# A change to a kernel

A Trainium2 kernel in raw Bass. Each change is traced through the code before it is run; then its result is given, and at the end why.

## The inputs

From the reference program:

~~~python
D_MODEL = 2048
BATCH = 1
SEQ = 256
DEPTH = 2
CHUNK = 64
N_META = 16
ROPE_THETA = 500000.0
NORM_EPS = 1e-5
N_A_LAYERS = DEPTH // 2
N_B_LAYERS = DEPTH - N_A_LAYERS
A_HEADS = 8
A_HEAD_DIM = D_MODEL // (2 * A_HEADS)
A_ROT = A_HEAD_DIM // 4
A_QBLOCK = 128
B_HEAD_DIM = 64
B_Q_HEADS = D_MODEL // B_HEAD_DIM
B_KV_HEADS = 4
B_GROUP = B_Q_HEADS // B_KV_HEADS
B_ROT = B_HEAD_DIM // 4
WINDOW = 128
WINDOW_CHUNKS = WINDOW // CHUNK
DEPTH_2 = 1
Q_BLOCK = 128
SB_HEAD_DIM = 128
SB_WIDTH = D_MODEL // 4
SB_HEADS = SB_WIDTH // SB_HEAD_DIM
FOX_HEAD_DIM = 128
FOX_WIDTH = D_MODEL // 4
FOX_HEADS = FOX_WIDTH // FOX_HEAD_DIM
RWKV_HEAD_DIM = 64
RWKV_WIDTH = D_MODEL // 2
RWKV_HEADS = RWKV_WIDTH // RWKV_HEAD_DIM
DECAY_LORA = 64
AAA_LORA = 64
GATE_LORA = 160
RWKV_IN = 3 * RWKV_WIDTH + DECAY_LORA + AAA_LORA + GATE_LORA
N_BRANCHES = 3
N_IN = 3 * SB_WIDTH + 3 * FOX_WIDTH + FOX_HEADS + RWKV_IN + N_BRANCHES * D_MODEL
D_FF = 4 * D_MODEL
RMS_EPS = 1e-6
def setup_inputs(seed=0):
    out = dict(first_inputs(seed))
    for name, value in second_inputs(seed + 1).items():
        if name != "x":
            out[name + "_2"] = value
    return out
def setup_inputs(seed=0):
    import zlib
    import numpy as np
    out = dict(_drawn_inputs(seed))
    spreads = {}
    factors = {'a_lambda_k2': 3.162,
     'a_subln': 4.431,
     'kv_norm': 8.0,
     'b_norm': 8.0,
     'b_sinks': 8.0,
     'rwkv_k_k_2': 51.884,
     'rwkv_ln_w_2': 2.737,
     'rwkv_ln_b_2': 25.241}
    for name, (base, spread) in spreads.items():
        noise = np.random.default_rng([zlib.crc32(name.encode()), seed]).standard_normal(out[name].shape)
        drawn = base * np.exp(spread * noise) if base else spread * noise
        out[name] = jnp.asarray(drawn.astype(out[name].dtype))
    for name, factor in factors.items():
        out[name] = (out[name] * factor).astype(out[name].dtype)
    return out
~~~

## The kernel

This version passes the check below. Parts that the changes do not touch are left out, as marked.

~~~python
from contextlib import ExitStack
import concourse.bass as bass
import numpy as np
from concourse import mybir
ALU = mybir.AluOpType
ACT = mybir.ActivationFunctionType
F32 = mybir.dt.float32
F32R = mybir.dt.float32r
AX = mybir.AxisListType
D = 2048
SEQ = 256
META = 16
NT = SEQ + META
KT = D // 128
CHUNK = 64
# ... lines 16 to 24 left out
SCALE_B = 64 ** -0.5
# ... lines 26 to 36 left out
    at, n = {}, 0
    for name, size in sizes:
        at[name] = (n, n + size)
# ... lines 40 to 45 left out
LEVELS = (1, 2, 4, 8, 16, 32)
C_AT, C_N = columns([("ident", 128), ("ones", 128), ("hones", 128), ("tri", 128), ("after", 128),
# ... lines 48 to 53 left out
        self.sem, self.per = sem, len(names)
# ... lines 55 to 57 left out
    def step(self, name):
        self.now += 1
        if self.at_[name] != self.now:
            raise ValueError(f"step {name} out of order, at {self.now}")
        self.now %= self.per
        return 1
    def at(self, name, i=0):
        return self.at_[name] + self.per * i
# ... lines 66 to 77 left out
def build(nc, w, x, params, consts, lora, rows, out, spill):
    with ExitStack() as ctx:
# ... lines 80 to 85 left out
        C = sb("C", [128, C_N])
# ... lines 87 to 103 left out
        ps = ctx.enter_context(nc.psum_tensor("ps", [128, 8, 512], F32))
# ... lines 105 to 127 left out
        def phase(name, **steps):
            return {e: Steps(sem(f"{name}_{e}"), s.split()) for e, s in steps.items()}
# ... lines 130 to 187 left out
        def opening(pe, phase_name, acc, rh, rl, n, split, t=0):
            q = FIRST[phase_name] + t
            pe.wait_ge(hi_done, q + 1)
            for kts in (range(12), range(12, KT)):
                for kt in kts:
                    if kt % split.size == 0:
                        pe.wait_ge(split.V.sem, split.V.at(f"l{kt // split.size}"))
# ... lines 195 to 202 left out
        def opening_two(pe, phase_name, accs, rh, rl, n, split):
            for kts in (range(12), range(12, KT)):
                for t, acc in enumerate(accs):
                    q = FIRST[phase_name] + t
                    pe.wait_ge(hi_done, q + 1)
                    for kt in kts:
                        if t == 0 and kt % split.size == 0:
                            pe.wait_ge(split.V.sem, split.V.at(f"l{kt // split.size}"))
# ... lines 211 to 219 left out
        def opening_by_quarter(pe, phase_name, accs, rh, rl, n, split):
# ... lines 221 to 236 left out
            for k in range(2):
                pe.wait_ge(split.V.sem, split.V.at(f"l{k}"))
# ... lines 239 to 242 left out
            pe.wait_ge(split.V.sem, split.V.at("l2"))
# ... lines 244 to 247 left out
            pe.wait_ge(split.V.sem, split.V.at("l3"))
# ... lines 249 to 492 left out
        class Product:
# ... lines 494 to 497 left out
            def high(self, eng, t, quarters):
# ... lines 499 to 501 left out
                for k in quarters:
                    eng.wait_ge(self.split.V.sem, self.split.V.at(f"l{k}"))
# ... lines 504 to 518 left out
            def ends_two(self, eng):
                eng.wait_ge(SB["v"].sem, SB["v"].at("gate", STEPS_B - 1))
# ... lines 521 to 526 left out
            def pe(self, eng):
                def body(i):
                    for t in range(8):
# ... lines 530 to 540 left out
                        if first(i, t, self.split) and self.split.size == 4:
                            opening(eng, self.units, ps[:, 0, :], *self.rhs, self.n, self.split).then_inc(tile_done, 1)
# ... lines 543 to 648 left out
        def start_dve(dve):
# ... lines 650 to 678 left out
            for name, ready, o, i_ in (("a0", (A.sem, A.at("q1")), q[:, 0], q[:, 1]),
                                       ("a1", (A.sem, A.at("q3")), q[:, 2], q[:, 3]),
                                       ("a2", (V.sem, V.at("a1")), q[:, 0], q[:, 2]),
# ... lines 682 to 721 left out
        def attn_a_pe(pe):
            A, T, V = SA["a"], SA["t"], SA["v"]
            p0, p1, pm = fa["p0"], fa["p1"], fa["pm"]
# ... lines 725 to 804 left out
                ins = nc.tensor.transpose(ps[0:META, 3, 128 * d:128 * d + 128], fa["vT"][:, d, 256:NT], c("ident"))
            ins\
                .then_inc(T.sem, T.step("vt"))
        def attn_a_act(act):
            A, T, V = SA["a"], SA["t"], SA["v"]
            for i in range(HEADS_A):
# ... lines 811 to 847 left out
                act.wait_ge(V.sem, V.at("nb", i))
# ... lines 849 to 862 left out
                nc.scalar.activation(fa["ga"][:, 0, :], ps[:, 0, 0:NT], ACT.Silu)\
                    .then_inc(A.sem, A.step("g0"))
# ... lines 865 to 888 left out
        def attn_a_dve(dve):
            A, T, V = SA["a"], SA["t"], SA["v"]
            swap = [(r + 16) % 32 for r in range(32)]
            p0, p1, pm = fa["p0"], fa["p1"], fa["pm"]
# ... lines 893 to 920 left out
            def gate(i, d):
# ... lines 922 to 924 left out
            for i in range(HEADS_A):
# ... lines 926 to 940 left out
                nc.vector.tensor_tensor(st[:, A_NB:A_NB + 6], st[:, A_MX:A_MX + 6], st[:, A_NS:A_NS + 6], ALU.mult)\
                    .then_inc(V.sem, V.step("nb"))
# ... lines 943 to 951 left out
                nc.vector.reciprocal(st[:, A_RR:A_RR + 6], st[:, A_RS:A_RS + 6])\
                    .then_inc(V.sem, V.step("rr"))
                dve.wait_ge(V.sem, V.at("rr", i))
# ... lines 955 to 1009 left out
        a_out = Product("a_out", "a_out", (hh, hl), NT, xT, add=True, split=split_ao, after="kv")
# ... lines 1011 to 1013 left out
        YB = phase("gain_b", a="y0 y1 y2 y3")["a"]
        split_b = Split("split_b", og, (hh, hl), SEQ)
        split_bo = Split("split_bo", og, (gh, gl), SEQ)
        SK = phase("kv", a="c0 c1 k10 m10 k11 m11", t="vt",
                   v="rs cosr sinr shuf rsin rcos radd k00 m00 k01 m01 v2 v3 neg0 neg1 neg2 neg3 neg4 ns v table")
        STEPS_B = 4 * GROUPS_B
        SQ = phase("b_q", a="q", v="rcos shuf rsin radd")
        SB = phase("attn_b", a="e0 e1 e2 e3 es wx g", t="sc wt pv",
                   v="ma mb nb sn den rr p0 p1 p2 p3 w2 gate o")
        f2 = carve([("pair", 2 * KT * NT), ("rs", NT), ("cosr", NT), ("sinr", NT), ("kd", 4, NT), ("v2", 5, 256), ("q", 2, 256), ("sh", 256), ("xc", 256),
                    ("p0", 6, 64), ("p1", 10, 64), ("wx", 512), ("w2", 512), ("gb", 2, 256), ("stb", 32), ("ns", 32),
                    ("kv", 4, NT), ("ksh", 2, NT)])
        B_MX, B_NB, B_SN, B_RS, B_RR = 0, 8, 12, 16, 20
        def kv_pe(pe):
            early = early_kv.V
            for t in range(4):
                acc = ps[:, t, :]
                if t >= 2:
                    tile(pe, "kv", t, 0, 0, [(acc, kh, kl, ALL)], NT).then_inc(tile_done, 1)
# ... lines 1033 to 1042 left out
        def kd_copy(eng_copy, steps, h, e):
            to = f2["kd"][64 * h:64 * h + 64].rearrange("p (a b) n -> p a b n", b=2)[:, :, e, :]
            of = f2["kv"][64 * e:64 * e + 64, 0:2, :]
            eng_copy(to[:, :, META:NT], of[:, :, 0:SEQ]).then_inc(steps.sem, steps.step(f"k{h}{e}"))
            eng_copy(to[:, :, 0:META], of[:, :, SEQ:NT]).then_inc(steps.sem, steps.step(f"m{h}{e}"))
# ... lines 1048 to 1121 left out
        def attn_b_pe(pe):
            A, T, V = SB["a"], SB["t"], SB["v"]
            q, kd, v2, p0, p1 = f2["q"], f2["kd"], f2["v2"], f2["p0"], f2["p1"]
            wx, w2 = f2["wx"], f2["w2"]
            def quad(o, lhsT, rhs, start=True, stop=True):
                return nc.tensor.matmul(o, lhsT, rhs, start=start, stop=stop, skip_group_check=True)
# ... lines 1128 to 1131 left out
            for s in range(STEPS_B):
# ... lines 1133 to 1149 left out
                if s:
                    pe.wait_ge(V.sem, V.at("gate", s - 1))
# ... lines 1152 to 1156 left out
                pe.wait_ge(V.sem, V.at("p3", s))
# ... lines 1158 to 1163 left out
                for b in (3, 4):
                    turn(ps[:, 7, 128 * b - 384:128 * b - 256], p1, b)
                turn(ps[:, 7, 256:384], p0, 0)
                turn(ps[:, 7, 384:512], p1, 0)\
# ... lines 1168 to 1175 left out
                pe.wait_ge(V.sem, V.at("w2", s))
                if s:
                    pe.wait_ge(V.sem, V.at("o", s - 1))
                for cross, b, w_, at in ((1, 0, w2, 384), (0, 0, w2, 256), (1, 1, wx, 128), (0, 1, wx, 0),
                                         (1, 2, wx, 384), (0, 2, wx, 256), (1, 3, w2, 0), (1, 4, w2, 128)):
                    for a in range(2):
                        h_, r_ = (slice(64 * x, 64 * x + 64) for x in (a, a ^ cross))
                        ins = quad(ps[h_, 4 + cross, 0:128], v2[r_, b, 64 * g:64 * g + 64], w_[r_, at:at + 128],
# ... lines 1184 to 1186 left out
        def attn_b_act(act):
            A, T, V = SB["a"], SB["t"], SB["v"]
            stb = f2["stb"]
            def query(s):
                n = 0 if s == 0 else 2 * s - 1
                act.wait_ge(tile_done, done("b", n))
                nc.scalar.activation(f2["q"][:, s % 2, :], ps[:, 0, 0:256], ACT.Copy)\
                    .then_inc(SQ["a"].sem, SQ["a"].step("q"))
                round_weights(act, "b", n + 2)
            query(0)
            for s in range(STEPS_B):
                ends = s == STEPS_B - 1
                act.wait_ge(V.sem, V.at("sn", s))
                if s:
                    act.wait_ge(T.sem, T.at("wt", s - 1))
                for k in range(4):
                    o = (f2["p0"] if k < 2 else f2["p1"]).rearrange("p (b a) n -> p b a n", a=2)[:, :, (0, 1, 1, 0)[k], :]
                    i_ = ps[:, 2 + k % 2, 0:192] if k < 2 else ps[:, k, 192:512]
                    i_ = i_.rearrange("p (b n) -> p b n", n=64)
                    nc.scalar.activation(o, i_, ACT.Exp, bias=stb[:, B_NB + k:B_NB + k + 1], scale=SCALE_B,
                                         accum_out=stb[:, B_RS + k:B_RS + k + 1])\
                        .then_inc(A.sem, A.step(f"e{k}"))
                nc.scalar.activation(stb[:, B_SN:B_SN + 4], stb[:, B_SN:B_SN + 4], ACT.Exp)\
                    .then_inc(A.sem, A.step("es"))
                if not ends:
                    query(s + 1)
                if s in (5, 9, 13):
                    split_bo.quarter_act(act, SB["v"], SB["v"].at("o", s - 2), s // 4 - 1)
                act.wait_ge(T.sem, T.at("wt", s))
                nc.scalar.activation(f2["wx"], ps[:, 6, :], ACT.Copy)\
                    .then_inc(A.sem, A.step("wx"))
                n = 2 + 2 * s - ends
                act.wait_ge(V.sem, V.at("gate", s))
# ... lines 1220 to 1224 left out
        def attn_b_dve(dve):
            A, T, V = SB["a"], SB["t"], SB["v"]
            stb, p0, p1 = f2["stb"], f2["p0"], f2["p1"]
# ... lines 1228 to 1247 left out
            flat = ps[:, 4:7, :].rearrange("p a b -> p (a b)")
            nc.vector.tensor_copy(f2["v2"].rearrange("p a b -> p (a b)"), flat[:, 0:1280])\
                .then_inc(SK["v"].sem, SK["v"].step("v"))
            dve.wait_ge(SK["v"].sem, SK["v"].at("v"))
            nc.vector.tensor_copy(ps[:, 5, 256:512], f2["sinr"][:, 0:256])\
                .then_inc(SK["v"].sem, SK["v"].step("table"))
            dve.wait_ge(SK["v"].sem, SK["v"].at("table"))
            for s in range(STEPS_B):
                at = P_AT["sinks"][0] + 2 * s
                sink = P[:, at:at + 2].unsqueeze(1).to_broadcast([128, 2, 2])
                neg_sink = f2["ns"][:, 2 * s:2 * s + 2].unsqueeze(1).to_broadcast([128, 2, 2])
                def s4(k):
                    return stb[:, k:k + 4].rearrange("p (a b) -> p a b", a=2)
                dve.wait_ge(T.sem, T.at("sc", s))
                nc.vector.tensor_reduce(stb[:, 0:2], ps[:, 2:4, 0:192], AX.X, ALU.max)\
                    .then_inc(V.sem, V.step("ma"))
                nc.vector.tensor_reduce(stb[:, 2:4], ps[:, 2:4, 192:512], AX.X, ALU.max)\
                    .then_inc(V.sem, V.step("mb"))
                dve.wait_ge(V.sem, V.at("mb", s))
                nc.vector.scalar_tensor_tensor(out=s4(B_NB), in0=s4(B_MX), scalar=-SCALE_B, in1=neg_sink,
                                               op0=ALU.mult, op1=ALU.min)\
                    .then_inc(V.sem, V.step("nb"))
                dve.wait_ge(V.sem, V.at("nb", s))
                nc.vector.tensor_tensor(s4(B_SN), sink, s4(B_NB), ALU.add)\
                    .then_inc(V.sem, V.step("sn"))
                dve.wait_ge(A.sem, A.at("es", s))
                nc.vector.tensor_tensor(stb[:, B_RR:B_RR + 4], stb[:, B_RS:B_RS + 4], stb[:, B_SN:B_SN + 4], ALU.add)\
                    .then_inc(V.sem, V.step("den"))
                dve.wait_ge(V.sem, V.at("den", s))
                nc.vector.reciprocal(stb[:, B_RR:B_RR + 4], stb[:, B_RR:B_RR + 4])\
                    .then_inc(V.sem, V.step("rr"))
                dve.wait_ge(V.sem, V.at("rr", s))
                for k in range(4):
                    w_ = (p0 if k < 2 else p1).rearrange("p (b a) n -> p b a n", a=2)[:, :, (0, 1, 1, 0)[k], :]
                    nc.vector.tensor_scalar(w_, w_, stb[:, B_RR + k:B_RR + k + 1], None, ALU.mult)\
# ... lines 1283 to 1286 left out
                nc.vector.tensor_copy(f2["w2"], ps[:, 7, :])\
                    .then_inc(V.sem, V.step("w2"))
                dve.wait_ge(tile_done, done("b", 2 + 2 * s - (s == STEPS_B - 1)))
                nc.vector.tensor_tensor(f2["gb"][:, s % 2, :], ps[:, 1, 0:256], f2["rs"][:, 0:256], ALU.mult)\
                    .then_inc(V.sem, V.step("gate"))
# ... lines 1292 to 1299 left out
        b_out = Product("b_out", "b_out", (gh, gl), SEQ, xT, add=True, split=split_bo, after="zz")
        two = TwoNorms("two", ("fin", "mix_pre"), SEQ, b_out.blocks(),
                       carve([("pairs", 2 * PAIR), ("sq", 2, 2 * SEQ), ("sum", 2 * SEQ), ("gain", KT), ("col", 4), ("rs", SEQ)]))
        NCH = SEQ // CHUNK
        VALUES = (8, 9, 10, 11, 23, 24, 25, 26)
        SZ = phase("zz", a=" ".join(f"z{t}" for t in range(3, 33) if t not in VALUES))["a"]
        SLZ = phase("land_z", v="om l0 l1 l2 l3 l4 l5")["v"]
        SS = phase("rw_small", a="tanh sig0 sig2 sig1", v=" ".join(f"d{k} n{k} m{k}" for k in range(3)))
        fr = carve([("pair_y", KT * SEQ), ("gc", 6, 256), ("aq", 8, 128), ("bx", 8, 64), ("cx", 8, 64), ("LT", 8, 64),
# ... lines 1309 to 1317 left out
        tmp = {n: og[:, 2 * k:2 * k + 2, 0:256] for k, n in enumerate("r k v kk".split())}
# ... lines 1319 to 1432 left out
        def zz_act(act):
# ... lines 1434 to 1458 left out
            act.dma_start(fr["lw"], lora[:, 0:2, :]).then_inc(lora_in, 16)
# ... lines 1460 to 1486 left out
            mask = c("not_after").unsqueeze(1).to_broadcast([128, 4, 128])
# ... lines 1488 to 1512 left out
            S = SS["a"]
# ... lines 1514 to 1525 left out
            act.wait_ge(V.sem, V.at("nb"))
# ... lines 1527 to 1541 left out
        def zz_dve(dve):
            A, T, V, Q = ST["a"], ST["t"], ST["v"], SS["v"]
            flat = "p a b -> p (a b)"
# ... lines 1545 to 1547 left out
            dve.wait_ge(two.V.sem, two.V.at("z2"))
# ... lines 1549 to 1555 left out
            after = c("after").unsqueeze(1).to_broadcast([128, 4, 128])
# ... lines 1557 to 1590 left out
            mask = c("future").unsqueeze(1).to_broadcast([128, 4, 128])
# ... lines 1592 to 1606 left out
            nc.vector.tensor_scalar(st[:, F_NB:F_NB + 8], st[:, F_MX:F_MX + 8], -1.0, None, ALU.mult)\
                .then_inc(V.sem, V.step("nb"))
            dve.wait_ge(A.sem, A.at("x7"))
            nc.vector.reciprocal(st[:, F_RR:F_RR + 8], st[:, F_RS:F_RS + 8])\
                .then_inc(V.sem, V.step("rr"))
            dve.wait_ge(V.sem, V.at("rr"))
# ... lines 1613 to 1621 left out
            def landed(t):
                p_, q = (t - 27) // 3, (t - 27) % 3
                o = tmp["rkv"[q]][:, p_, 1:256]
# ... lines 1625 to 1631 left out
            nc.vector.tensor_tensor(yl[:, 4:8, :], ybank, yh[:, 4:8, :].bitcast(F32), ALU.subtract)\
                .then_inc(V.sem, V.step("yb"))
            for t in (30, 31, 32):
                landed(t)
        lv = LEVELS[1:]
        ROUNDS = RW_TILES // 2
        NB = 2 * NCH
# ... lines 1639 to 1650 stand in the diff
        SF = phase("fill", a="f0 f1 f2 f3 f4 g4 f5 f6 f7 f8 f9 f10 f11 f12 f13 f14 f15 g15")["a"]
        SL = phase("land", v="l5 l6 l7 l8 l9 l10")["v"]
        SHB = phase("first_half", t="b4 b15")["t"]
        SKN = phase("key_norm", v="max rec kkn")["v"]
# ... lines 1655 to 1657 left out
        Xv = {"M": (fr["M"], fr["cx"])}
# ... lines 1659 to 1664 left out
        def in_pairs(x):
            return x.rearrange("p (a n) t -> p a (n t)", a=2)
# ... lines 1667 to 1684 left out
        def fill(pe, i, parts):
            for part in parts:
                t, k = part // 6, part % 6
                q = FIRST["rounds"] + 16 * i + t
                slot = q % 2
                if k == 0:
                    pe.wait_ge(hi_done, q + 1)
                    freed(pe, i, t)
                if t in (4, 15):
                    if k == 0:
                        pe.wait_ge(ST["v"].sem, ST["v"].at("yb"))
                    if k == 3:
                        pe.wait_ge(SF.sem, SF.at(("f3", "f14")[t == 15], i))
                    ob, piece = k // 3, k % 3
                    o = ps[:, 6 + ob, :]
                    if piece < 2:
                        at = 256 * piece
                        for kt in range(4 * piece, 4 * piece + 4):
                            nc.tensor.matmul(o[:, at:at + 256], wh[:, slot, 8 * ob + kt, :], yh[:, kt, :],
                                             start=(kt == 0), stop=False, skip_group_check=True)
                            nc.tensor.matmul(o[:, at:at + 256], wh[:, slot, 8 * ob + kt, :], yl[:, kt, :],
                                             start=False, stop=False, skip_group_check=True)
                    else:
                        pe.wait_ge(lo_done, 2 * q + ob + 1)
                        for kt in range(8):
                            at = 256 * (kt // 4)
                            ins = nc.tensor.matmul(o[:, at:at + 256], wl[:, slot, 8 * ob + kt, :], yh[:, kt, :],
                                                   start=False, stop=(kt % 4 == 3), skip_group_check=True)
                        if ob == 0:
                            ins.then_inc(SHB.sem, SHB.step(f"b{t}"))
                        else:
                            ins.then_inc(tile_done, 1)
                    continue
                acc = ps[:, bank(t), 0:SEQ]
                if k < 4:
                    for kt in range(4 * k, 4 * k + 4):
                        mm(acc, wh[:, slot, kt, :], hh[:, kt, 0:SEQ], start=(kt == 0), stop=False)
                        mm(acc, wh[:, slot, kt, :], hl[:, kt, 0:SEQ], start=False, stop=False)
                else:
                    pe.wait_ge(lo_done, 2 * q + k - 3)
                    for kt in range(8 * (k - 4), 8 * (k - 4) + 8):
                        ins = mm(acc, wl[:, slot, kt, :], hh[:, kt, 0:SEQ], start=False, stop=(kt == 15))
                    if k == 5:
                        ins.then_inc(tile_done, 1)
# ... lines 1729 to 1742 left out
        def gate_out(act, i, t):
# ... lines 1744 to 1755 left out
            else:
                z_, p_ = LAND[t]
                if t == 5:
                    act.wait_ge(SW["v"].sem, SW["v"].at("rkk", i))
                if t == 7:
                    act.wait_ge(SW["v"].sem, SW["v"].at("bonus", i))
# ... lines 1762 to 1794 left out
        def rwkv_pe(pe):
            A, T, V, HA, HT, HV = SW["a"], SW["t"], SW["v"], SH["a"], SH["t"], SH["v"]
            aq, bx, cx, S, lw = fr["aq"], fr["bx"], fr["cx"], fr["S"], fr["lw"]
            X, Y, T1 = fr["X"], fr["Y"], tmp["enc"].rearrange("p a (n t) -> p (a n) t", t=CHUNK)
            id64, cent = c("id64"), c("cent")
            def quad(o, lhsT, rhs, start=True, stop=True):
                return nc.tensor.matmul(o, lhsT, rhs, start=start, stop=stop, skip_group_check=True)
            cells = [(b, p_, NCH * p_ + b, halves()[r], halves()[r ^ p_])
                     for b in range(NCH) for p_ in range(2) for r in range(2)]
            def norm_kk(i):
                pe.wait_ge(HA.sem, HA.at("sqk", i))
                mm(ps[:, 3, :], c("hones"), fr["CA"].rearrange("p a b -> p (a b)"))\
# ... lines 1807 to 1826 left out
            for i in range(ROUNDS):
                if i == 0:
                    fill(pe, i, range(0, 10))
                    norm_kk(0)
                    fill(pe, i, range(10, 36))
                else:
                    fill(pe, i, range(0, 36))
                pe.wait_ge(V.sem, V.at("c", i))
# ... lines 1835 to 1846 stand in the diff
                        ins = quad(ps[h_, 4 + p_, 256:512], c("ones")[r_, 0:64], tmp["enc"][r_, p_, :])
                ins\
                    .then_inc(T.sem, T.step("bon"))
                fill(pe, i, range(36, 42))
                pe.wait_ge(V.sem, V.at("yb2", i))
                for at, src in ((0, bx), (256, cx)):
                    for b, p_, k, r_, h_ in cells:
                        quad(ps[h_, p_, at + 64 * b:at + 64 * b + 64], src[r_, k, :], id64[r_, :])
                for b, p_, k, r_, h_ in cells:
                    ins = quad(ps[h_, 2 + p_, 64 * b:64 * b + 64], tmp["v"][r_, p_, CHUNK * b:CHUNK * b + CHUNK],
                               cent[r_, :])
                ins\
                    .then_inc(T.sem, T.step("tr"))
# ... lines 1860 to 1885 stand in the diff
                def ahead_r(n):
                    for at, p_, k, r_, h_ in chunk[n]:
                        ins = quad(ps[r_, 4 + p_, 0:64], fr["CA"][h_, k, :], fr["vT"][h_, k, :], stop=(n == 0))
                    return ins
                def ahead_y(n):
                    for at, p_, k, r_, h_ in chunk[n]:
                        quad(ps[r_, p_, 64 * n:64 * n + 64], fr["vT"][h_, k, :], fr["CQ"][h_, k, :], start=(n == 0),
                             stop=False)
                ahead_r(0)\
                    .then_inc(T.sem, T.step("R0"))
                ahead_y(0)
                for n in range(NCH):
                    two, y_ = chunk[n], slice(64 * n, 64 * n + 64)
                    if n:
                        pe.wait_ge(V.sem, V.at(f"P{n - 1}", i))
                        for at, p_, k, r_, h_ in two:
                            quad(ps[r_, 4 + p_, 0:64], aq[r_, k, 0:64], S[r_, at:at + 64], start=False)
                        for at, p_, k, r_, h_ in two:
                            ins = quad(ps[r_, p_, y_], S[r_, at:at + 64], aq[r_, k, 64:128], start=False, stop=False)
                        ins\
                            .then_inc(T.sem, T.step(f"R{n}"))
                    fill(pe, i, range(68 + 4 * n, 70 + 4 * n))
                    pe.wait_ge(V.sem, V.at(f"R{n}", i))
                    for at, p_, k, r_, h_ in two:
                        ins = quad(ps[h_, 4 + p_, 64:128], Y[r_, k, :], fr["R"][r_, at:at + 64])
                    ins\
                        .then_inc(T.sem, T.step(f"U{n}"))
                    if n < NCH - 1:
# ... lines 1914 to 1924 stand in the diff
                        .then_inc(T.sem, T.step(f"y{n}"))
                    fill(pe, i, range(70 + 4 * n, 72 + 4 * n))
                fill(pe, i, range(84, 86))
# ... lines 1928 to 1931 left out
                mm(ps[:, 4, :], c("hones"), tmp["t1"].rearrange("p a b -> p (a b)"))\
                    .then_inc(T.sem, T.step("var"))
                fill(pe, i, range(86, 88))
                if i < ROUNDS - 1:
                    norm_kk(i + 1)
                fill(pe, i, range(88, 96))
        def rwkv_act(act):
            A, T, V, HA, HT, HV = SW["a"], SW["t"], SW["v"], SH["a"], SH["t"], SH["v"]
            flat = "p a b -> p (a b)"
            def decays(i):
                act.wait_ge(V.sem, V.at("cb", i))
                nc.scalar.activation(ps[:, 0, :], tmp["t1"].rearrange(flat), ACT.Exp, scale=-DECAY)\
                    .then_inc(A.sem, A.step("ea"))
                act.wait_ge(A.sem, A.at("g", i))
                nc.scalar.activation(ps[:, 5, :], tmp["ec"].rearrange(flat), ACT.Exp, scale=-DECAY)\
                    .then_inc(A.sem, A.step("ec"))
                nc.scalar.activation(ps[:, 2, :], tmp["ec"].rearrange(flat), ACT.Exp, scale=DECAY)\
                    .then_inc(A.sem, A.step("enc"))
                ends = tmp["ec"][:, :, CHUNK - 1:SEQ:CHUNK]
                act.wait_ge(A.sem, A.at("enc", i))
                nc.scalar.activation(ends, ends, ACT.Exp, scale=-DECAY)\
                    .then_inc(A.sem, A.step("end"))
# ... lines 1954 to 1961 left out
            for i in range(ROUNDS):
# ... lines 1963 to 1973 left out
                if i < ROUNDS - 1:
                    act.dma_start(fr["lw"], lora[:, 2 * i + 2:2 * i + 4, :]).then_inc(lora_in, 16)
# ... lines 1976 to 1979 left out
                for p_ in range(2):
                    nc.scalar.activation(tmp["g"][:, p_, :], low_g(i)[:, p_, :], ACT.Copy)\
                        .then_inc(A.sem, A.step(("g0", "g")[p_]))
# ... lines 1983 to 1991 left out
                nc.scalar.activation(in_pairs(fr["vT"]), ps[:, 2:4, 0:256], ACT.Copy)\
                    .then_inc(A.sem, A.step("vT"))
                nc.scalar.activation(in_pairs(fr["bT"]), ps[:, 0:2, 0:256], ACT.Copy, scale=-1.0)\
                    .then_inc(A.sem, A.step("bT"))
                nc.scalar.activation(in_pairs(fr["cT"]), ps[:, 0:2, 256:512], ACT.Copy)\
# ... lines 1997 to 2005 stand in the diff
                        take(act, i, 9)
                    if k == 4:
                        take(act, i, 10)
                for n in range(NCH):
                    act.wait_ge(T.sem, T.at(f"U{n}", i))
                    nc.scalar.activation(fr["U"].rearrange("p (a b) -> p a b", a=2), ps[:, 4:6, 64:128], ACT.Copy)\
# ... lines 2012 to 2019 left out
                nc.scalar.activation(tmp["t1"], tmp["enc"], ACT.Square)\
# ... lines 2021 to 2035 left out
        def rwkv_dve(dve):
            A, T, V, HA, HT, HV = SW["a"], SW["t"], SW["v"], SH["a"], SH["t"], SH["v"]
            aq, bx, cx, S = fr["aq"], fr["bx"], fr["cx"], fr["S"]
            flat = "p a b -> p (a b)"
            r, k, v, kk, ec, enc, t1 = (tmp[n] for n in "r k v kk ec enc t1".split())
            g, bon = tmp["g"], tmp["bon"]
            def mask(name):
                return c(name).unsqueeze(1).to_broadcast([128, NB, 64])
            def mask4(name):
                return c(name).unsqueeze(1).unsqueeze(1).to_broadcast([128, 2, NCH, 64])
            def blocks(x):
                return x.rearrange("p a (n t) -> p a n t", t=CHUNK)
            def of(x):
                return x.rearrange("p (a n) t -> p a n t", a=2)
# ... lines 2050 to 2068 left out
            for i in range(ROUNDS):
                dve.wait_ge(A.sem, A.at("w1", i))
                nc.vector.tensor_tensor_scan(ec.rearrange(flat), c("reset"), ps[:, 0, :], 0.0, ALU.mult, ALU.add)\
                    .then_inc(V.sem, V.step("cum"))
                dve.wait_ge(V.sem, V.at("cum", i))
                if i:
                    dve.wait_ge(V.sem, V.at("gy", i - 1))
                nc.vector.tensor_tensor(t1.rearrange(flat), ec.rearrange(flat), ps[:, 0, :], ALU.subtract)\
                    .then_inc(V.sem, V.step("cb"))
# ... lines 2078 to 2081 left out
                dve.wait_ge(A.sem, A.at("a1", i))
# ... lines 2083 to 2086 left out
                dve.wait_ge(V.sem, V.at("am1", i))
                nc.vector.scalar_tensor_tensor(out=k, in0=pair(4), scalar=1.0, in1=k, op0=ALU.add, op1=ALU.mult)\
                    .then_inc(V.sem, V.step("k2"))
                dve.wait_ge(A.sem, A.at("ea", i))
# ... lines 2091 to 2093 left out
                dve.wait_ge(A.sem, A.at("ec", i))
# ... lines 2095 to 2097 left out
                nc.vector.tensor_tensor(kk, kk, pair(1), ALU.mult)\
                    .then_inc(V.sem, V.step("ka"))
                dve.wait_ge(A.sem, A.at("enc", i))
                dve.wait_ge(V.sem, V.at("ka", i))
# ... lines 2102 to 2110 left out
                dve.wait_ge(V.sem, V.at("rk1", i))
                nc.vector.tensor_tensor(enc, pair(5), k, ALU.mult)\
                    .then_inc(V.sem, V.step("rkk"))
# ... lines 2114 to 2117 left out
                nc.vector.tensor_tensor(fr["LT"], lt[:, :, 0:64], mask("strict"), ALU.mult)\
                    .then_inc(V.sem, V.step("LT"))
                nc.vector.scalar_tensor_tensor(out=fr["BQ"], in0=lt[:, :, 64:128], scalar=-1.0, in1=mask("incl"),
                                               op0=ALU.mult, op1=ALU.mult)\
                    .then_inc(V.sem, V.step("BQ"))
                nc.vector.tensor_tensor(fr["CA"], cc[:, :, 0:64], mask("strict"), ALU.mult)\
                    .then_inc(V.sem, V.step("CA"))
                nc.vector.tensor_tensor(fr["CQ"], cc[:, :, 64:128], mask("incl"), ALU.mult)\
                    .then_inc(V.sem, V.step("CQ"))
                first_y = (lt[:, 0:4, 0:64], lt[:, 4:8, 0:64])
                across = tuple(zip(halves(), reversed(halves())))
                def mask_y(p_, name):
                    nc.vector.tensor_tensor(first_y[p_], first_y[p_], mask("lev1")[:, 0:4, :], ALU.mult)\
                        .then_inc(V.sem, V.step(name))
                    dve.wait_ge(V.sem, V.at(name, i))
                dve.wait_ge(V.sem, V.at("LT", i))
                mask_y(0, "ya0")
                nc.vector.tensor_tensor(fr["Y"][:, 0:4, :], mask("id64")[:, 0:4, :], first_y[0], ALU.subtract)\
                    .then_inc(V.sem, V.step("ya1"))
                mask_y(1, "yb0")
# ... lines 2138 to 2143 stand in the diff
                for (r_, h_), name in zip(across, ("bonus1", "bonus")):
# ... lines 2145 to 2168 stand in the diff
                    for (r_, h_), name in zip(across, "zY"):
# ... lines 2170 to 2177 stand in the diff
                for n in range(NCH):
                    dve.wait_ge(T.sem, T.at(f"R{n}", i))
                    nc.vector.tensor_copy(fr["R"].rearrange("p (a b) -> p a b", a=2), ps[:, 4:6, 0:64])\
                        .then_inc(V.sem, V.step(f"R{n}"))
                    if n == NCH - 1:
                        break
                    dve.wait_ge(T.sem, T.at(f"y{n}", i))
                    end = ec[:, :, CHUNK * (n + 1) - 1:CHUNK * (n + 1)].to_broadcast([128, 2, 64])
                    S3 = S.rearrange("p (a b) -> p a b", a=2)
                    if n == 0:
                        nc.vector.tensor_tensor(S3, ps[:, 2:4, 0:64], end, ALU.mult)\
                            .then_inc(V.sem, V.step("P0"))
                    else:
# ... lines 2191 to 2193 left out
                        nc.vector.tensor_tensor(S3, ps[:, 2:4, 0:64], end, ALU.mult)\
                            .then_inc(V.sem, V.step(f"P{n}"))
                dve.wait_ge(T.sem, T.at(f"y{NCH - 1}", i))
                nc.vector.tensor_copy(enc, ps[:, 0:2, 0:256])\
# ... lines 2198 to 2205 left out
                nc.vector.tensor_tensor(pair(4), enc, pair(4), ALU.mult)\
# ... lines 2207 to 2425 left out
                    act.wait_ge(V.sem, V.at("both"))
# ... lines 2427 to 2453 left out
            nc.vector.tensor_tensor(fx["both"], P[:, a:a + KT], P[:, b:b + KT], ALU.mult)\
                .then_inc(V.sem, V.step("both"))
# ... lines 2456 to 2683 left out
        def _(sp):
# ... lines 2685 to 2696 left out
            sp.dma_start(C[:, :], consts).then_inc(cp_in, 16)
# ... lines 2698 to 2789 left out
def constants():
# ... lines 2791 to 2797 left out
    own, half = row % 64, col[:, 0:64]
# ... lines 2799 to 2946 left out
~~~

## The check

Each version is built for the chip and then run in the instruction-level simulator with its race detector on. The run must end, and the outputs must be finite and agree with the reference within bounds. A version can fail by a data race, a semaphore race, a deadlock, NaN or inf, wrong values, a read of memory that it has not written, or a refusal by the build. The simulator fills memory that was never written with NaN and refuses most reads of bytes that still belong to an earlier tile.

## Change 1, to the kernel above

~~~diff
--- before.py
+++ after.py
@@ -1639,12 +1639,13 @@
         SH = phase("rw_head", v="kk0 kk1", a="sqk nrm", t="kk")
         SLR = phase("low_rank", t="lora")["t"]
         SW = phase("rwkv",
-                   a="w0 w1 a0 a1 g0 g ea ec enc end vT bT cT " + " ".join(f"t1_{b}" for b in lv)
+                   a="w0 w1 a0 a1 g0 g ea ec enc end vT bT cT"
                      + " " + " ".join(f"U{n}" for n in range(NCH)) + " sqy root",
                    t="grams bon tr " + " ".join(f"T{b} dY{b}" for b in lv)
                      + " " + " ".join(f"R{n} U{n} y{n}" for n in range(NCH)) + " var",
-                   v="cum cb am0 am1 k2 a q ka b c rk0 rk1 rkk LT BQ CA CQ ya0 ya1 yb0 yb1 yb2 bonus0 bonus1 bonus x0 x1 M2 "
-                     "M4 X2 y2 z2 Y2 M8 X4 y4 z4 Y4 M16 X8 y8 z8 Y8 M32 X16 y16 z16 Y16 y32 z32 Y32 "
+                   v="cum cb am0 am1 k2 a q ka b c rk0 rk1 rkk LT BQ CA CQ ya0 ya1 yb0 yb1 yb2 xa1 xb1 X1 bonus0 bonus1 bonus M2 "
+                     "M4 masks t1_2 y2 z2 Y2 xa2 xb2 X2 M8 t1_4 y4 z4 Y4 xa4 xb4 X4 M16 t1_8 y8 z8 Y8 xa8 xb8 X8 M32 t1_16 "
+                     "y16 z16 Y16 xa16 xb16 X16 t1_32 y32 z32 Y32 "
                      + " ".join(f"R{n} S{n} P{n}" if 0 < n < NCH - 1 else (f"R{n} P{n}" if n == 0 else f"R{n}")
                                 for n in range(NCH))
                      + " ys grec gn gl0 gl1 gb gy")
@@ -1835,12 +1836,10 @@
                 for b, p_, k, r_, h_ in cells:
                     quad(ps[h_, p_, 128 * b:128 * b + 128], bx[r_, k, :], aq[r_, k, :])
                 for b, p_, k, r_, h_ in cells:
-                    quad(ps[h_, 2 + p_, 128 * b:128 * b + 128], cx[r_, k, :], aq[r_, k, :])
-                pe.wait_ge(V.sem, V.at("rkk", i))
-                for b, p_, k, r_, h_ in cells:
-                    ins = quad(ps[h_, 4 + p_, 64 * b:64 * b + 64], aq[r_, k, 0:64], bx[r_, k, :])
+                    ins = quad(ps[h_, 2 + p_, 128 * b:128 * b + 128], cx[r_, k, :], aq[r_, k, :])
                 ins\
                     .then_inc(T.sem, T.step("grams"))
+                pe.wait_ge(V.sem, V.at("rkk", i))
                 for p_ in range(2):
                     for r in range(2):
                         r_, h_ = halves()[r], halves()[r ^ p_]
@@ -1860,26 +1859,20 @@
                 fill(pe, i, range(42, 48))
                 for step, l in enumerate(lv):
                     pe.wait_ge(V.sem, V.at(f"M{l}", i))
-                    if step:
-                        pe.wait_ge(V.sem, V.at(f"X{lv[step - 1]}", i))
+                    pe.wait_ge(V.sem, V.at(f"X{lv[step - 1] if step else 1}", i))
                     M = Xv["M"][step % 2]
                     for b, p_, k, r_, h_ in cells:
                         ins = quad(ps[r_, 4 + p_, 64 * b:64 * b + 64], M[h_, k, :], X[h_, k, :])
                     ins\
                         .then_inc(T.sem, T.step(f"T{l}"))
-                    fill(pe, i, range(48 + 4 * step, 50 + 4 * step))
-                    pe.wait_ge(A.sem, A.at(f"t1_{l}", i))
-                    pe.wait_ge(V.sem, V.at(f"Y{lv[step - 1]}" if step else "yb2", i))
-                    for b in range(NCH):
-                        own = cells[4 * b:4 * b + 4]
-                        for b, p_, k, r_, h_ in own:
-                            if l != lv[-1]:
-                                quad(ps[h_, 4 + p_, 256 + 64 * b:320 + 64 * b], Y[r_, k, :], T1[r_, k, :])
-                        for b, p_, k, r_, h_ in own:
-                            ins = quad(ps[h_, 3 - p_, 64 * b:64 * b + 64], T1[r_, k, :], Y[r_, k, :])
+                    split = (50 if l == lv[-1] else 49) + 4 * step
+                    fill(pe, i, range(48 + 4 * step, split))
+                    pe.wait_ge(V.sem, V.at(f"t1_{l}", i))
+                    for b, p_, k, r_, h_ in cells:
+                        ins = quad(ps[h_, 3 - p_, 64 * b:64 * b + 64], T1[r_, k, :], Y[r_, k, :])
                     ins\
                         .then_inc(T.sem, T.step(f"dY{l}"))
-                    fill(pe, i, range(50 + 4 * step, 52 + 4 * step))
+                    fill(pe, i, range(split, 52 + 4 * step))
                 pe.wait_ge(V.sem, V.at(f"Y{lv[-1]}", i))
                 pe.wait_ge(A.sem, A.at("vT", i))
                 chunk = [[(64 * p_, p_, k, r_, h_) for b, p_, k, r_, h_ in cells[4 * n:4 * n + 4]] for n in range(NCH)]
@@ -1914,11 +1907,11 @@
                         for at, p_, k, r_, h_ in two:
                             quad(ps[r_, 2 + p_, 0:64], fr["cT"][h_, k, :], fr["vT"][h_, k, :], stop=False)
                         ahead_y(n + 1)
+                        ahead_r(n + 1)
                     pe.wait_ge(A.sem, A.at(f"U{n}", i))
                     if n < NCH - 1:
                         for at, p_, k, r_, h_ in two:
                             quad(ps[r_, 2 + p_, 0:64], fr["bT"][h_, k, :], fr["U"][h_, at:at + 64], start=False)
-                        ahead_r(n + 1)
                     for at, p_, k, r_, h_ in two:
                         ins = quad(ps[r_, p_, y_], fr["U"][h_, at:at + 64], fr["BQ"][h_, k, :], start=False)
                     ins\
@@ -1997,9 +1990,6 @@
                     .then_inc(A.sem, A.step("cT"))
                 take(act, i, 7)
                 for k, l in enumerate(lv):
-                    act.wait_ge(T.sem, T.at(f"T{l}", i))
-                    nc.scalar.activation(tmp["enc"], ps[:, 4:6, 0:256], ACT.Copy)\
-                        .then_inc(A.sem, A.step(f"t1_{l}"))
                     if k == 1:
                         take(act, i, 8)
                     if k == 2:
@@ -2138,6 +2128,14 @@
                 for (r_, h_), name in zip(across, ("yb1", "yb2")):
                     nc.vector.tensor_tensor(fr["Y"][r_, 4:8, :], mask("id64")[r_, 0:4, :], first_y[1][h_], ALU.subtract)\
                         .then_inc(V.sem, V.step(name))
+                def turn_y(after, l):
+                    dve.wait_ge(V.sem, V.at(after, i))
+                    nc.vector.transpose(fr["X"][:, 0:4, :].rearrange(flat), fr["Y"][:, 0:4, :].rearrange(flat))\
+                        .then_inc(V.sem, V.step(f"xa{l}"))
+                    for (r_, h_), name in zip(across, ("xb", "X")):
+                        nc.vector.transpose(fr["X"][h_, 4:8, :].rearrange(flat), fr["Y"][r_, 4:8, :].rearrange(flat))\
+                            .then_inc(V.sem, V.step(f"{name}{l}"))
+                turn_y("yb2", 1)
                 dve.wait_ge(T.sem, T.at("bon", i))
                 nc.vector.tensor_tensor(bon[:, 0, :], ps[:, 4, 256:512], v[:, 0, :], ALU.mult)\
                     .then_inc(V.sem, V.step("bonus0"))
@@ -2145,24 +2143,22 @@
                     nc.vector.tensor_tensor(bon[r_, 1, :], ps[h_, 5, 256:512], v[r_, 1, :], ALU.mult)\
                         .then_inc(V.sem, V.step(name))
                 land(dve, i, 5)
-                first_x = ps[:, 4:6, 0:256].rearrange("p a (n t) -> p a n t", t=CHUNK)
-                nc.vector.tensor_tensor(first_x, first_x, mask4("lev1t"), ALU.mult)\
-                    .then_inc(V.sem, V.step("x0"))
-                dve.wait_ge(V.sem, V.at("x0", i))
-                nc.vector.tensor_tensor(of(fr["X"]), mask4("id64"), first_x, ALU.subtract)\
-                    .then_inc(V.sem, V.step("x1"))
                 nc.vector.tensor_tensor(fr["M"], fr["LT"], mask(f"lev{lv[0]}"), ALU.mult)\
                     .then_inc(V.sem, V.step(f"M{lv[0]}"))
                 dve.wait_ge(T.sem, T.at("tr", i))
                 nc.vector.tensor_tensor(cx, fr["LT"], mask(f"lev{lv[1]}"), ALU.mult)\
                     .then_inc(V.sem, V.step(f"M{lv[1]}"))
                 land(dve, i, 6)
+                dve.wait_ge(A.sem, A.at("cT", i))
+                a = C_AT[f"lev{lv[2]}"][0]
+                nc.vector.tensor_copy(ps[:, 0, 256:448], C[:, a:a + 192])\
+                    .then_inc(V.sem, V.step("masks"))
+                dve.wait_ge(V.sem, V.at("masks", i))
                 for step, l in enumerate(lv):
+                    dve.wait_ge(T.sem, T.at(f"T{l}", i))
+                    nc.vector.tensor_copy(enc, ps[:, 4:6, 0:256])\
+                        .then_inc(V.sem, V.step(f"t1_{l}"))
                     dve.wait_ge(T.sem, T.at(f"dY{l}", i))
-                    if l != lv[-1]:
-                        nc.vector.tensor_tensor(in_pairs(fr["X"]), in_pairs(fr["X"]), ps[:, 4:6, 256:512],
-                                                ALU.subtract)\
-                            .then_inc(V.sem, V.step(f"X{l}"))
                     own = fr["Y"][:, 0:4, :].rearrange(flat)
                     nc.vector.tensor_tensor(own, own, ps[:, 3, 0:256], ALU.subtract)\
                         .then_inc(V.sem, V.step(f"y{l}"))
@@ -2170,8 +2166,11 @@
                         other = fr["Y"][r_, 4:8, :].rearrange(flat)
                         nc.vector.tensor_tensor(other, other, ps[h_, 2, 0:256], ALU.subtract)\
                             .then_inc(V.sem, V.step(f"{name}{l}"))
+                    if l != lv[-1]:
+                        turn_y(f"Y{l}", l)
                     if step + 2 < len(lv):
-                        nc.vector.tensor_tensor(Xv["M"][step % 2], fr["LT"], mask(f"lev{lv[step + 2]}"), ALU.mult)\
+                        level = ps[:, 0, 256 + 64 * step:320 + 64 * step].unsqueeze(1).to_broadcast([128, NB, 64])
+                        nc.vector.tensor_tensor(Xv["M"][step % 2], fr["LT"], level, ALU.mult)\
                             .then_inc(V.sem, V.step(f"M{lv[step + 2]}"))
                     if step != 1:
                         land(dve, i, {0: 7, 2: 8, 3: 9, 4: 10}[step])
~~~

### Trace

1. The diff, hunk by hunk.
 - Phase `SW`: list `a` loses `t1_*`. List `v` gains `xa/xb` for levels 1 to 16, `X1`, `masks` and `t1_*`, and loses `x0 x1`.
 - `rwkv_pe` grams: the third product (banks 4 and 5, columns 0:256) is gone. `grams` is signalled before the `rkk` wait.
 - Level loop on PE: waits `X1` at step 0, waits `V t1_l` instead of `A t1_l`, drops the X products (banks 4/5, 256:512), and splits the fill differently.
 - Chunk loop on PE: `ahead_r(n + 1)` (banks 4/5, columns 0:64) moves above the wait for `A U{n}`.
 - `rwkv_act`: the copy of T into `tmp["enc"]` is removed.
 - `rwkv_dve`: `turn_y` fills `fr["X"]` from `fr["Y"]` by transposes. Three masks are copied to `ps[:, 0, 256:448]`. The T copy into `enc` now runs here. M8, M16 and M32 read masks from bank 0.

2. Does the new step list match the code? `step` raises on any mismatch. DVE issues `yb1 yb2`, then `xa1 xb1 X1`, `bonus0 bonus1 bonus`, `M2`, `M4`, `masks`. In the loop, step 0 gives `t1_2 y2 z2 Y2 xa2 xb2 X2 M8`. Step 2 ends `X8 M32`. Step 3 gives `t1_16 y16 z16 Y16 xa16 xb16 X16` with no M. Step 4 gives `t1_32 y32 z32 Y32`. The list reads the same. On ACT, `cT` is now followed by `U0`, also as listed.

3. Is a VectorE transpose enough for a 64 by 64 cell? The Trainium skill's VectorE page says it turns 32×32 blocks independently. Y starts as identity minus the level-1 part and each level doubles its diagonal block: 4 after l=2, 32 after l=16. X16 is the last X read, by T32, so every off-diagonal 32-block is still zero. `if l != lv[-1]` skips the turn after level 32. The diagonal 32-blocks stay where they are, so the result is the true transpose.

4. Are the partitions right? Cells read `X[h_, k, :]` and `Y[r_, k, :]`. For k 0:4, `h_` equals `r_` and one transpose covers all rows. For k 4:8 they are opposite halves, and `fr["X"][h_, 4:8, :]` comes from `fr["Y"][r_, 4:8, :]` over `across`. The old X was identity minus the transposed gram times `lev1t` on rows `h_`, which equals Y transposed. The values agree.

5. Is X ordered? `turn_y` waits `yb2` or `Y{l}`, later counts than every Y write it reads. PE waits `X1` at step 0 and `X{lv[step-1]}` later. Overwriting X2 happens after DVE has waited `dY2`, and T2 precedes dY2 on PE, where matmuls complete in program order. In the next round, X1 is written after DVE met `dY32`. Closed.

6. Is `enc` safe? The bonus product reads it after `rkk`. DVE writes `t1_2` only after `T2`, later than `bon` on PE. `t1_4` is written after `dY2` was met, so T1's reader is done. dY reads `T1[r_, k, :]`, the same partitions where T was written. The T wait orders bank 4/5 writes before the copy, and T4 waits `X2`, later than `t1_2`. Closed.

7. Does dY2 overwrite banks 2 and 3 while ACT reads them for `vT`? The old path ordered this through ACT's `t1_2`. Now DVE has `dve.wait_ge(A.sem, A.at("cT", i))` before `masks` and `t1_2`; `cT` counts after `vT`, and PE waits `t1_2`. Closed.

8. Do T2's writes to banks 4/5 meet the bonus reads at 256:512? PE waits `M2`, a later V count than `bonus`. Closed. The earlier `grams` signal covers only banks 0 to 3, all that LT, BQ, CA and CQ read; the `rkk` wait remains before the bonus product.

9. Bank 0 as mask store: `cT` is the last ACT read of columns 256:512, and the copy waits for it. M8, M16 and M32 read slices 256:320, 320:384 and 384:448 for steps 0 to 2. The next named PE write of bank 0 is `ahead_y(0)`, behind the `Y32` wait. Each M instruction has one PSUM tensor input, which is legal. That lev8, lev16 and lev32 stand side by side in C, and that `bank(t)` avoids bank 0, rest on left-out lines.

10. Does the new fill split stall anything? Step 1 fills part 52, then 53 to 55. Part 53 finishes tile 8, before `land` 8 at step 2. Step 4 fills 64 and 65 before waiting `t1_32`, so tile 10 is finished before `land` 10. The ranges still cover 48 to 67 once. No cycle appears in printed lines.

11. Chunk loop, n=0. PE writes `ps[h_, 4 + p_, 64:128]` and increments T `U0`. ACT runs `act.wait_ge(T.sem, T.at("U0"))`, then reads `ps[:, 4:6, 64:128]` into `fr["U"]` and increments A `U0`. PE meanwhile issues the cT·vT product into banks 2/3, `ahead_y(1)` into banks 0/1, and now `ahead_r(1)` into `ps[r_, 4 + p_, 0:64]`. Only after that comes `pe.wait_ge(A.sem, A.at("U0", i))`.

12. Is there another wait between ACT's read and `ahead_r(1)`? The last PE wait is V `R0`, for DVE's copy out of banks 4:6, met before the U0 product. The T increment for U0 orders ACT after PE's product, not PE's later writes after ACT. Nothing closes the gap. The columns differ (0:64 against 64:128), so no bytes overlap. The bank is the same, however, and p_=0 and 1 with both halves cover every quadrant of banks 4 and 5. The Trainium skill's PSUM page states that a TensorE write and a ScalarE read in one bank × quadrant collide even at disjoint columns, raise PSUM_COLLISION, and corrupt the reader.

13. Could the old order have had the same exposure? There, `ahead_r(n + 1)` stood after the `A U{n}` wait and was ordered behind the read. n=1 and n=2 repeat the new fault (`ahead_r(2)`, `ahead_r(3)`). At n=3, `n < NCH - 1` is false and nothing is issued. It occurs in every round, first at round 0, n=0.

14. Is accumulation hurt too? `ahead_r(n + 1)` clears bits in banks 4/5, where the finished U product needs no further addition. The later `aq`·S product adds on columns 0:64 with its bits set. Values would be right if the collision were ignored.

15. Weighing: step list, transpose, X, `enc` and banks 2/3 close. The mask copy depends partly on left-out lines. The definite fault is the unordered same-bank pair: TensorE writes banks 4/5 for chunk n+1 while ScalarE reads U{n} from them. It is forecast to be met first, as a PSUM bank conflict in the first round.

Verdict before the run: it fails with a data race (chance of passing: 17 in 100).

### Result

The version failed with a data race.

~~~text
PsumBankConflict: PSUM bank conflict (core 0): Activation READ(ps) and the earlier PE WRITE(ps) both use PSUM bank 4, partitions 0-31, and nothing orders them: the earlier instruction is PE instruction #9596 and engine Activation is only synchronized with PE instructions through #9587.
Prior Instruction I-16303 :  PE Matmult out=[dt.float32@ps_set+2048:[[4096, 64], [1, 64]]] in=[dt.float32@arena_set+11840:[[19114, 64], [1, 64]], dt.float32@arena_set+8768:[[19114, 64], [1, 64]]] start_tensor_calc=True stop_tensor_calc=False tile_size=(64, 64) tile_position=(0, 0) 
Current Instruction I-1642 : ACT Activation wait:S[rwkv_t]>=15 out=[dt.float32@arena_set+17664:[[19114, 128], [1, 128]]] in=[dt.float32@ps_set+2112:[[4096, 128], [512, 2], [1, 64]], 0, 1, 0] func=ActivationFunctionType.Copy  update:S[rwkv_a]++1
~~~

## Trying a fix

Step 12 found this fault. Activation's read at column offset 2112, behind `rwkv_t` >= 15, is the copy of `ps[:, 4:6, 64:128]` into `fr["U"]`; the PE write at 2048, past #9587, is `ahead_r(n + 1)`. It must again follow the wait for `U{n}` from ACT.

~~~diff
--- before.py
+++ after.py
@@ -1908,9 +1908,9 @@
                             quad(ps[r_, 2 + p_, 0:64], fr["cT"][h_, k, :], fr["vT"][h_, k, :], stop=False)
                         ahead_y(n + 1)
-                        ahead_r(n + 1)
                     pe.wait_ge(A.sem, A.at(f"U{n}", i))
                     if n < NCH - 1:
                         for at, p_, k, r_, h_ in two:
                             quad(ps[r_, 2 + p_, 0:64], fr["bT"][h_, k, :], fr["U"][h_, at:at + 64], start=False)
+                        ahead_r(n + 1)
                     for at, p_, k, r_, h_ in two:
                         ins = quad(ps[r_, p_, y_], fr["U"][h_, at:at + 64], fr["BQ"][h_, k, :], start=False)
~~~

PE meets ACT's `U{n}` count before it writes banks 4 and 5 again, for n = 0, 1 and 2, and DVE's copy of R is already covered by the wait for V `R{n}`. This is the order of the passing kernel, so no count changes. The level loop, the transposes and the masks ran before the reported read without an error in the first round; later rounds and the final values remain the risk. Chance of passing: 85 in 100.

The patched version passed the check.

The run confirms that the named pair is ordered and that nothing else in the changed version fails the check; the patched version was not run on a chip. The patch cures the fault: each `ahead_r(n + 1)` is again held behind ACT's read. It gives up the one moved line, and with it the overlap with that read. Directly after the `U{n}` wait, before the bT·U quads, would be another place. No run tested any one of the other hunks alone.

## Why change 1 failed

The deciding rule is in the message and on the Trainium skill's PSUM page: two engines may not use one bank × quadrant unordered. That page measured TensorE writes against ScalarE reads, disjoint columns included: an error and mostly wrong data for the reader. Before the change, PE's wait for A `U{n}` protected these lines. A chip would be exposed whenever the accesses overlap.

The trace in hindsight. The forecast was right. Steps 11 and 12 decided it, and both hold: they follow `ahead_r(1)` past the `U0` signal and find no wait behind ACT's read. Step 9 left open the adjacency of the masks in C and `bank(t)`. The patched version keeps the mask copy, the VectorE transposes and the `enc` copy as the change wrote them and passes, so those show no fault in the check; it settles nothing about the chip. The trace named no second fault, and none appeared.

To carry over. When a matmul is moved above a wait in raw Bass, check which other engine's PSUM reads and writes that wait was holding it behind, by bank and quadrant. Disjoint columns do not remove the need for an order between the two.
